# A change to a kernel

A Trainium2 kernel in raw Bass. Each change is traced through the code before it is run; then its result is given, and at the end why.

## The inputs

From the reference program:

~~~python
D_MODEL = 1024
BATCH = 1
SEQ = 512
DEPTH = 1
CHUNK = 64
EPS = 1e-6
ATTN_HEADS = 16
ATTN_KV_HEADS = 4
HEAD_DIM = 64
WINDOW = 128
WINDOW_CHUNKS = WINDOW // CHUNK
ROPE_THETA = 10000.0
Q_W = ATTN_HEADS * HEAD_DIM
KV_W = ATTN_KV_HEADS * HEAD_DIM
SSD_INNER = 2 * D_MODEL
SSD_HEAD_DIM = 64
SSD_HEADS = SSD_INNER // SSD_HEAD_DIM
SSD_GROUPS = 4
SSD_HPG = SSD_HEADS // SSD_GROUPS
SSD_STATE = 128
SSD_CONV = 4
BC_W = SSD_GROUPS * SSD_STATE
SSD_CONV_DIM = SSD_INNER + 2 * BC_W
D_FF = 2816
FFN_CONV = 3
IN_WIDTHS = (Q_W, KV_W, KV_W, SSD_INNER, SSD_CONV_DIM, SSD_HEADS, D_MODEL, D_MODEL)
D_IN = sum(IN_WIDTHS)
kernel_name = "hybrid_swa_sink_ssd_convffn_block"
_drawn_inputs = setup_inputs
def setup_inputs(seed: int = 0) -> dict:
    key = jax.random.key(seed)
    ks = jax.random.split(key, 24)
    nrm = lambda k, shape, scale: jax.random.normal(k, shape, jnp.float32) * scale
    gain = lambda k, n: 1.0 + nrm(k, (DEPTH, n), 0.05)
    dt0 = jnp.exp(jax.random.uniform(ks[6], (DEPTH, SSD_HEADS), jnp.float32,
                                     math.log(1e-3), math.log(1e-1)))
    offsets = jax.random.randint(ks[1], (BATCH, 1), 0, 4096, dtype=jnp.int32)
    return {
        "x": nrm(ks[0], (BATCH, SEQ, D_MODEL), 1.0),
        "positions": offsets + jnp.arange(SEQ, dtype=jnp.int32)[None, :],
        "mix_pre_norm": gain(ks[2], D_MODEL),
        "w_in": nrm(ks[3], (DEPTH, D_MODEL, D_IN), D_MODEL ** -0.5),
        "attn_sinks": nrm(ks[4], (DEPTH, ATTN_HEADS), 0.5),
        "ssd_conv_w": nrm(ks[5], (DEPTH, SSD_CONV, SSD_CONV_DIM), SSD_CONV ** -0.5),
        "ssd_conv_b": nrm(ks[7], (DEPTH, SSD_CONV_DIM), 0.02),
        "ssd_dt_bias": dt0 + jnp.log(-jnp.expm1(-dt0)),
        "ssd_a_log": jnp.log(jax.random.uniform(ks[8], (DEPTH, SSD_HEADS), jnp.float32, 1.0, 16.0)),
        "ssd_d": 1.0 + nrm(ks[9], (DEPTH, SSD_HEADS), 0.05),
        "ssd_norm": gain(ks[10], SSD_INNER),
        "w_attn_out": nrm(ks[11], (DEPTH, Q_W, D_MODEL), Q_W ** -0.5),
        "w_ssd_out": nrm(ks[12], (DEPTH, SSD_INNER, D_MODEL), SSD_INNER ** -0.5),
        "w_out": nrm(ks[13], (DEPTH, D_MODEL, D_MODEL), D_MODEL ** -0.5),
        "mix_post_norm": gain(ks[14], D_MODEL),
        "ffn_pre_norm": gain(ks[15], D_MODEL),
        "w_up": nrm(ks[16], (DEPTH, D_MODEL, 2 * D_FF), D_MODEL ** -0.5),
        "ffn_conv_w": nrm(ks[17], (DEPTH, FFN_CONV, 2 * D_FF), FFN_CONV ** -0.5),
        "ffn_conv_b": nrm(ks[18], (DEPTH, 2 * D_FF), 0.02),
        "w_down": nrm(ks[19], (DEPTH, D_FF, D_MODEL), D_FF ** -0.5),
        "ffn_post_norm": gain(ks[20], D_MODEL),
    }
def setup_inputs(seed=0):
    import zlib
    import numpy as np
    out = dict(_drawn_inputs(seed))
    spreads = {}
    factors = {'attn_sinks': 8.0, 'ffn_conv_b': 3.464}
    for name, (base, spread) in spreads.items():
        noise = np.random.default_rng([zlib.crc32(name.encode()), seed]).standard_normal(out[name].shape)
        drawn = base * np.exp(spread * noise) if base else spread * noise
        out[name] = __import__('jax').numpy.asarray(drawn.astype(out[name].dtype))
    for name, factor in factors.items():
        out[name] = (out[name] * factor).astype(out[name].dtype)
    return out
~~~

## The kernel

This version passes the check below. Parts that the changes do not touch are left out, as marked.

~~~python
from contextlib import ExitStack
import concourse.bass as bass
from concourse import mybir
F32 = mybir.dt.float32
F32R = mybir.dt.float32r
I32 = mybir.dt.int32
ALU = mybir.AluOpType
ACT = mybir.ActivationFunctionType
AX_X = mybir.AxisListType.X
P = 128
EPS = 1e-6
ROPE_THETA = 10000.0
# ... lines 13 to 16 left out
def hybrid_block(nc, x, positions, mix_pre_norm, w_in, attn_sinks, ssd_conv_w, ssd_conv_b, ssd_dt_bias,
                 ssd_a_log, ssd_d, ssd_norm, w_attn_out, w_ssd_out, w_out, mix_post_norm,
                 ffn_pre_norm, w_up, ffn_conv_w, ffn_conv_b, w_down, ffn_post_norm, out):
    S, D = x.shape[1], x.shape[2]
    NT, KD = S // P, D // P
    NG = 4
    HD, QH = 64, 4
    SH = 8
    QW, KW = QH * HD, HD
    XW = SH * HD
    BLK = 2048
    QKV = QW + 2 * KW
    NH = NG * SH
    QKV0 = QKV + NH
    HALF = HD // 2
    INNER, STATE_W = NG * XW, NG * P
# ... lines 33 to 39 left out
    C_GA = C_DT + NG * SH
# ... lines 41 to 44 left out
    KI = INNER // P
# ... lines 46 to 48 left out
    PER_G = 7
    NR1 = KI + KD + 2 * KF + FTAPS * 2 * KF - P
    N_C1 = PER_G * NG
# ... lines 52 to 59 left out
    with ctx:
        def sb(name, shape, dt=F32, where=ctx):
            return where.enter_context(nc.sbuf_tensor(name, shape, dt))
        def sem(name):
            return ctx.enter_context(nc.semaphore(name))
# ... lines 65 to 70 left out
        yT = sb("yT", [P, KI, S])
# ... lines 72 to 76 left out
        xin = yT[:, 0:8, :].rearrange("p a b -> p (a b)").rearrange("p (t d) -> p t d", t=NT)
        junk = yT[:, 8:16, :].rearrange("p a b -> p (a b)")
        gctx = ExitStack()
        hp = sb("hp", [P, 3, NG * SH], where=gctx)
        sinks = sb("sinks", [P, NG * QH], where=gctx)
        skip = sb("skip", [P, INNER // P], where=gctx)
        cosT = sb("cosT", [P, NT, HALF], where=gctx)
        sinT = sb("sinT", [P, NT, 2, HALF], where=gctx)
        tri = sb("tri", [P, P], where=gctx)
        above_f = sb("above_f", [P, P], where=gctx)
        qkv_sb = sb("qkv_sb", [P, NT, QKV0], where=gctx)
        qk_rot = sb("qk_rot", [P, NT, QW + 2 * KW], where=gctx)
        rtmp = sb("rtmp", [P, QW + KW], where=gctx)
        va = sb("va", [P, NT + 1, HD], where=gctx)
        qB = sb("qB", [P, QH, S], where=gctx)
        kB = sb("kB", [P, S], where=gctx)
        b_tok = sb("b_tok", [P, S], where=gctx)
        xdt = sb("xdt", [P, XW], where=gctx)
        conv = sb("conv", [P, 6, S], where=gctx)
# ... lines 96 to 104 stand in the diff
        ones = sb("ones", [P, P], where=gctx)
        sum_s = sb("sum_s", [P, NT, NH], where=gctx)
        adt = sb("adt", [P, NT * NH], where=gctx)
        dt_s = sb("dt_s", [P, NT, NH], where=gctx)
        dec = sb("dec", [P, 3, NT, NH], where=gctx)
        state = sb("state", [P, XW], where=gctx)
        xdtd = sb("xdtd", [P, XW], where=gctx)
        sm = sb("sm", [P, 4, QH], where=gctx)
        cb_m = qkv_sb[:, :, 0:P]
        dtw = decay_m[:, 0:6, :]
        sum_rows = decay_m[:, 6:8, :]
# ... lines 116 to 120 left out
        gctx.close()
        def two(v):
            return v.rearrange("p a b -> p (a b)")
        scale_of = conv[:, 0, :].rearrange("p (t c) -> p t c", t=NT)
# ... lines 125 to 129 left out
        work = yT[:, 8:16, :]
# ... lines 131 to 133 left out
        normw = oT[:, 0:4, :].rearrange("p a b -> p (a b)").rearrange("p (w d) -> p w d", w=2)
        ps = ctx.enter_context(nc.psum_tensor("ps", [P, 8, 512], F32))
        S_ = {}
        for name in (
            "x_in0", "x_in1", "x_in2", "x_in3", "consts_in", "par_in", "par2_in", "posT_ok", "pool_c", "loaded0", "loaded1", "hi_done", "lo_done", "blk_done",
            "band_zero", "dve_chain", "pool_chain", "xsq", "rstd", "xn", "xT_mm", "u_plain", "uhi_ok", "u_ok", "u2_ok", "parT_mm", "par_ok",
            "ang_ok", "rope_tab", "hp_ok",
# ... lines 141 to 147 stand in the diff
            "up_mm", "ftap", "fconv", "ftanh", "f_ok", "fhi_ok", "flo_ok", "fpar_ok", "dn_mm", "e_sq", "e_rstd", "e_ok", "stored",
        ):
            S_[name] = sem(name)
        s = S_
        loaded = [s["loaded0"], s["loaded1"]]
        x_in = [s[f"x_in{t}"] for t in range(NT)]
        block = ctx.enter_context(nc.Block())
        def bank(b, n=512):
            return ps[:, b, 0:n]
        def plain(t):
            return two(work[:, 2 * t:2 * t + 2, :]).rearrange("p (k c) -> p k c", k=KD)
        def tile_done(eng, G, f):
            if f % 2 == 0:
                eng.wait_ge(s["conv_mm"], G * 3 + (f // 2 + 1))
            else:
                eng.wait_ge(s["blk_done"], G * PER_G + (3 + f // 2))
# ... lines 164 to 168 left out
        sum_scr = nc.dram_tensor("sum_rows_scratch", (2, P, P), F32).ap()
        def conv_col(G, f):
            return G + INNER // P if f == 0 else G + (INNER + STATE_W) // P if f == 1 else G * 4 + f - 2
        def group_heads(G):
            return slice(G * SH, (G + 1) * SH)
        def qkv_width(G):
            return QKV if G else QKV0
        def loaded_by(i, q, per=PER_G):
            return 64 * (i * per + q // 2 + 1)
        @block.sync
        def _(sp):
            def put(n, pieces):
                if n >= 2:
                    sp.wait_ge(s["lo_done"], n - 1)
                for at, (dst, src) in enumerate(pieces):
                    share = 32 if len(pieces) == 3 and at == 0 else 16 if len(pieces) == 3 else 64 // len(pieces)
                    sp.dma_start(dst, src).then_inc(loaded[n % 2], share)
            def rows_of(w, k0, nk, c0, width):
                return w[k0 * P:(k0 + nk) * P, c0:c0 + width].rearrange("(k p) n -> p k n", p=P)
            for t in range(2):
                sp.dma_start(xin[:, t, :], x2[t * P:(t + 1) * P, :]).then_inc(x_in[t], 16)
            sp.dma_start(nrow[:, :], mix_pre_norm[0].rearrange("(t c) -> t c", c=P)).then_inc(s["par_in"], 16)
            sp.dma_start(posi[:, :], positions[0].rearrange("(t c) -> t c", c=P)).then_inc(s["par_in"], 16)
            def late_parameters():
                for k in range(TAPS):
                    sp.dma_start(prow[k * XT:(k + 1) * XT, 0, :], ssd_conv_w[0, k].rearrange("(t c) -> t c", c=P)).then_inc(s["par2_in"], 16)
                sp.dma_start(prow[TAPS * XT:NCP, 0, :], ssd_conv_b[0].rearrange("(t c) -> t c", c=P)).then_inc(s["par2_in"], 16)
                rows = ffn_conv_w[0].rearrange("k (t c) -> (k t) c", c=P)
                sp.dma_start(prow[:, 2, :], rows[0:P]).then_inc(s["par2_in"], 16)
                at = 0
                for v in (ssd_norm[0], ffn_pre_norm[0], ffn_conv_b[0]):
                    n = v.shape[0] // P
                    sp.dma_start(prow[at:at + n, 1, :], v.rearrange("(t c) -> t c", c=P)).then_inc(s["par2_in"], 16)
                    at += n
                sp.dma_start(prow[at:at + FTAPS * 2 * KF - P, 1, :], rows[P:]).then_inc(s["par2_in"], 16)
            def qkv_half(g, h):
                n = PER_G * g + h
                v = raw[n % 2][:, 0:4 * qkv_width(g)].rearrange("p (k n) -> p k n", k=4)
                put(n, [(v[:, :, 0:QW], rows_of(w_in, 4 * h, 4, g * QW, QW)),
                        (v[:, :, QW:QW + KW], rows_of(w_in, 4 * h, 4, C_K + g * KW, KW)),
                        (v[:, :, QW + KW:QKV], rows_of(w_in, 4 * h, 4, C_V + g * KW, KW))]
                    + ([(v[:, :, QKV:QKV0], rows_of(w_in, 4 * h, 4, C_DT, NH))] if g == 0 else []))
            def wide(sl):
                return raw[sl].rearrange("p (k n) -> p k n", k=KD)
            def sums_of(g, t):
                return sum_scr[:, t * NH + g * SH:t * NH + (g + 1) * SH, :].rearrange("a h l -> a (h l)")
            def spread_sums(g, t):
# ... lines 216 to 223 stand in the diff
                sp.wait_ge(s["roots_out"], 16 * (g + 1))
                sp.dma_start(conv[:, 3, :], root_scr[g].rearrange("p t -> (p t)").partition_broadcast(P)).then_inc(s["roots_in"], 16)
            qkv_half(0, 0)
            for t in range(2, NT):
                sp.dma_start(xin[:, t, :], x2[t * P:(t + 1) * P, :]).then_inc(x_in[t], 16)
            late_parameters()
            qkv_half(0, 1)
            for j, v in enumerate((ssd_dt_bias, ssd_a_log, ssd_d)):
                sp.dma_start(hp[:, j, :], v[0].partition_broadcast(P)).then_inc(s["consts_in"], 16)
            sp.dma_start(sinks[:, :], attn_sinks[0].partition_broadcast(P)).then_inc(s["consts_in"], 16)
            for g in range(NG):
                n = PER_G * g
# ... lines 236 to 238 left out
                for r in range(2):
                    put(n + 3 + r, [(wide((n + 3 + r) % 2), rows_of(w_in, 0, KD, C_X + g * XW + 256 * r, 256))])
# ... lines 241 to 244 left out
                for r in range(2):
                    put(n + 5 + r, [(wide((n + 5 + r) % 2), rows_of(w_in, 0, KD, C_Z + g * XW + 256 * r, 256))])
                    if r == 0 and g == 0:
                        sp.wait_ge(s["rows_ok"], 2)
                        sp.dma_start(sum_scr.rearrange("a r l -> r a l"), sum_rows).then_inc(s["rows_out"], 16)
                        sp.wait_ge(s["rows_out"], 16)
# ... lines 251 to 274 left out
            for b in range(KD // 2):
                put(N_D + b, [(raw[b % 2].rearrange("p (k n) -> p k n", k=2), rows_of(w_o, 2 * b, 2, 0, D))])
                if b == 0:
                    sp.wait_ge(s["split_lo"], KD + KI)
                    sp.dma_start(resid, x2.rearrange("(t p) d -> p t d", p=P)).then_inc(s["res_in"], 16)
                if b == KD // 2 - 1:
                    sp.wait_ge(s["mg_lo"], KD - 2)
                    sp.dma_start(normw[:, 0, :], mix_post_norm[0].partition_broadcast(P)).then_inc(s["res_in"], 16)
                    sp.dma_start(normw[:, 1, :], ffn_post_norm[0].partition_broadcast(P)).then_inc(s["res_in"], 16)
# ... lines 284 to 287 left out
            for t in range(NT - 1):
                sp.wait_ge(s["e_ok"], t + 1)
                sp.dma_start(out2[t * P:(t + 1) * P, :], two(work[:, 2 * t:2 * t + 2, :])).then_inc(s["stored"], 16)
            for h in range(2):
                sp.wait_ge(s["e_ok"], NT + h)
                sp.dma_start(out2[S - P:S, 512 * h:512 * h + 512], work[:, 2 * NT - 2 + h, :]).then_inc(s["stored"], 16)
            sp.wait_ge(s["stored"], 16 * (NT + 1))
        @block.gpsimd
        def _(pool):
# ... lines 297 to 305 left out
            for k in range(HALF):
                f = float(bass_f32_inverse(k, HD))
# ... lines 308 to 314 left out
            def inverse_root(dst, ssum, scale, done):
                pool.tensor_scalar(dst, ssum, scale, EPS, ALU.mult, ALU.add).then_inc(s["pool_c"], 1)
# ... lines 317 to 329 left out
            pool.memset(kB[0:HD, HD:P], 0.0).then_inc(s["band_zero"], 1)
            pool.wait_ge(s["band_zero"], 2)
            pool.memset(va[HD:P, 0, :], 0.0).then_inc(s["band_zero"], 1)
# ... lines 333 to 338 left out
            link(pool.tensor_tensor(r3(w0[:, 0:NA]), small[:, 12:16].unsqueeze(2).to_broadcast([P, NT, HALF]),
                                    inv[:, :].unsqueeze(1).to_broadcast([P, NT, HALF]), ALU.mult))
            link(pool.tensor_scalar(w1[:, 0:NA], w0[:, 0:NA], 1.0 / 6.283185307179586, MAGIC, ALU.mult, ALU.add))
            link(pool.tensor_scalar(w1[:, 0:NA], w1[:, 0:NA], -MAGIC, None, ALU.add))
            for c in TWO_PI:
                link(pool.tensor_scalar(w1[:, NA:2 * NA], w1[:, 0:NA], -c, None, ALU.mult))
                link(pool.tensor_tensor(w0[:, 0:NA], w0[:, 0:NA], w1[:, NA:2 * NA], ALU.add))
# ... lines 346 to 349 left out
            pool.tensor_scalar(w0[:, NA:2 * NA], w1[:, NA:2 * NA], -1.0, 1.5707963267948966, ALU.mult, ALU.add).then_inc(s["ang_ok"], 1)
            def root_y(G):
                pool.wait_ge(s["mean_ok"], G + 1)
                pool.wait_ge(s["roots_out"], 16 * G)
                link(pool.tensor_scalar(small[:, 20:24], small[:, 16:20], 4 * EPS, None, ALU.add))
                pool.tensor_tensor(small[:, 20:24], small[:, 20:24], small[:, 0:1].to_broadcast([P, NT]), ALU.pow).then_inc(s["root_ok"], 1)
            def group(G):
                if G:
                    root_y(G - 1)
                view = lambda b: b[:, :].rearrange("p (h d) -> p h d", h=SH)
                for t in range(NT - 1):
                    T = G * NT + t
                    pool.wait_ge(s["decay_ok"], 1)
                    pool.wait_ge(s["st_mm"], G * (NT - 1) + t)
# ... lines 364 to 379 stand in the diff
            for k in range(KD - 2):
                pool.wait_ge(s["mg_hi"], k + 1)
                pool.tensor_tensor(ulo[:, k, :], oT[:, k, :], uhi[:, k, :].bitcast(F32), ALU.subtract).then_inc(s["mg_lo"], 1)
            for name, t in (("d", 0), ("d", 1), ("h", 0), ("h", 1), ("d", 2), ("d", 3), ("h", 2), ("h", 3)):
                if name == "d":
                    pool.wait_ge(s["d_sq"], t + 1)
# ... lines 386 to 394 left out
            link(pool.tensor_scalar(small[:, c:c + 1], small[:, 39 + NT:40 + NT], 1.0 / D, EPS, ALU.mult, ALU.add))
            pool.wait_ge(s["e_sq"], NT + 1)
            link(pool.tensor_scalar(small[:, c:c + 1], small[:, 40 + NT:41 + NT], 1.0 / D, small[:, c:c + 1], ALU.mult, ALU.add))
            pool.tensor_tensor(small[:, c:c + 1], small[:, c:c + 1], small[:, 0:1], ALU.pow).then_inc(s["e_rstd"], 1)
        @block.scalar
        def _(act):
# ... lines 401 to 436 left out
            for h in range(2):
                rows = slice(h * HD, (h + 1) * HD)
                act.activation(skip[rows, :], hp[rows, 2, :].rearrange("p (f a) -> p f a", a=2)[:, :, h], ACT.Copy).then_inc(s["hp_ok"], 1)
            def mean_y(G):
                act.wait_ge(s["norm_mm"], G + 1)
                act.wait_ge(s["root_ok"], G)
                act.activation(small[:, 16:20], ps[:, 7, 0:NT], ACT.Copy, scale=1.0 / XW).then_inc(s["mean_ok"], 1)
            def square_y(G):
                for f in range(4):
                    act.wait_ge(s["gated"], G * 4 + f + 1)
                    act.activation(conv[:, 2 + f, :], yT[:, G * 4 + f, :], ACT.Square).then_inc(s["squared"], 1)
            def split_o(k):
                act.activation(rhi[:, KD + k, :], oT[:, k, :], ACT.Copy).then_inc(s["split_hi"], 1)
            def group(G):
                def hi_next(j, width=BLK):
                    q = PER_G * G + j + 1
                    hi(q % 2, 64 * (q // 2 + 1), G * PER_G + j, width)
                def tap(f):
                    tile_done(act, G, f)
                    at = conv_col(G, f)
                    act.activation(conv[:, f, :], bank(4 + f % 4), ACT.Identity, scale=cw[:, TAPS - 1, at:at + 1],
                                   bias=cw[:, TAPS, at:at + 1]).then_inc(s["tapped"], 1)
                def tanh(f):
                    act.wait_ge(s["conv_ok"], G * 6 + (f + 1))
                    act.activation(tanh_c[:, f % 2, :], conv[:, f, :], ACT.Tanh).then_inc(s["tanhed"], 1)
                def tok(f):
                    act.wait_ge(s["tok_mm"], G * 5 + (f + 1))
                    if f == 0:
                        act.activation(b_tok[:, :], bank(TOK_BANK[0]), ACT.Copy).then_inc(s["tok_sb"], 1)
                    else:
                        act.activation(x_tok[:, :, (f - 1) * P:f * P], bank(TOK_BANK[f]).rearrange("p (t c) -> p t c", t=NT),
                                       ACT.Copy).then_inc(s["tok_sb"], 1)
                def gains(t, half):
                    T = G * NT + t
                    if half == 0:
                        act.wait_ge(s["sums_in"], 16 * (T + 1))
                        act.wait_ge(s["decay_ok"], 1)
                        act.wait_ge(s["y_mm"], T)
                    for h in range(4 * half, 4 * half + 4):
                        at = G * SH + h
                        ins = act.activation(decay_m[:, h, :], sums_bc[:, h, :], ACT.Relu, scale=-1.0, bias=sum_s[:, t, at:at + 1])
                    ins.then_inc(s["fell"], 1)
                    if half:
                        for q in range(2):
                            act.wait_ge(s["fell"], 2 * T + q + 1)
                            m = decay_m[:, 4 * q:4 * q + 4, :]
                            act.activation(m, m, ACT.Exp, scale=-1.0).then_inc(s["lexp"], 1)
                def skip_x(f):
                    act.wait_ge(s["hp_ok"], 3)
                    act.wait_ge(s["tok_mm"], G * 5 + f + 2)
                    act.activation(conv[:, 2 + f, :], conv[:, 2 + f, :], ACT.Copy,
                                   scale=skip[:, G * 4 + f:G * 4 + f + 1]).then_inc(s["skip_ok"], 1)
# ... lines 489 to 492 left out
                for t in range(NT):
                    if t < NT - 1:
                        act.wait_ge(s["qkv_mm"], G * (NT - 1) + (t + 1))
                    else:
                        act.wait_ge(s["blk_done"], G * PER_G + 2)
                    if t == 0:
                        act.wait_ge(s["o_mm"], G * NT)
                    vc = slice(QW + KW, QW + 2 * KW)
                    act.activation(va[0:64, t, :], ps[0:64, t, vc], ACT.Copy).then_inc(s["va_ok"], 1)
                    act.activation(va[64:128, t + 1, :], ps[64:128, t, vc], ACT.Copy).then_inc(s["va_ok"], 1)
                    act.activation(qkv_sb[:, t, 0:qkv_width(G)], bank(t, qkv_width(G)), ACT.Copy).then_inc(s["qkv_sb"], 1)
                if G:
                    mean_y(G - 1)
                hi_next(2)
                act.wait_ge(s["y_mm"], G * NT)
                tap(0)
# ... lines 509 to 515 stand in the diff
                def halves(a):
                    return a.rearrange("p (t b c) -> p t b c", b=2, c=HD)
                act.wait_ge(s["band_zero"], 3)
                up_, dn_ = slice(0, HD), slice(HD, P)
                for j in range(2):
                    act.wait_ge(s["qkT_mm"], G * 3 + (j + 1))
                    for a, r in ((0, up_), (1, dn_)):
                        for b, d in ((0, up_), (1, dn_)):
                            ins = act.activation(halves(qB[d, 2 * j + a, :])[:, :, b, :], halves(ps[r, j, :])[:, :, b, :],
                                                 ACT.Copy, scale=HD ** -0.5)
# ... lines 526 to 535 left out
                if G == 0:
                    act.wait_ge(s["decay_mm"], 1)
                    rows = [ps[:, 3, j * P:(j + 1) * P] for j in range(4)]
                    act.activation(sum_rows[:, 0, :], rows[3], ACT.Copy).then_inc(s["rows_ok"], 1)
                    act.activation(sum_rows[:, 1, :], rows[3], ACT.Exp).then_inc(s["rows_ok"], 1)
# ... lines 541 to 556 left out
                for t in range(NT):
                    T = G * NT + t
                    def softmax_exp():
                        act.wait_ge(s["smx"], T + 1)
                        act.wait_ge(s["pT_mm"], T)
                        for h in range(QH):
                            act.activation(probs[:, h, :], ps[:, 4 + h // 2, (h % 2) * P:(h % 2 + 1) * P], ACT.Exp,
                                           bias=sm[:, 2, h:h + 1], accum_out=sm[:, 0, h:h + 1]).then_inc(s["sexp"], 1)
                        act.activation(sm[:, 3, :], sm[:, 3, :], ACT.Exp).then_inc(s["sexp"], 1)
                    def tanh_gate(f):
                        if f % 2 == 0:
                            act.wait_ge(s["z_mm"], G * 2 + f // 2 + 1)
                        else:
                            act.wait_ge(s["blk_done"], G * PER_G + 6 + f // 2)
                        if f < 2:
                            act.wait_ge(s["silu_ok"], G * 6 + 5 + f)
                        else:
                            act.wait_ge(s["zg_ok"], G * 4 + f - 1)
                        act.activation(tanh_c[:, f % 2, :], bank(f % 2), ACT.Tanh, scale=0.5).then_inc(s["ztanh"], 1)
# ... lines 576 to 593 left out
                    act.wait_ge(s["pT_mm"], T + 1)
                    act.activation(pT[:, :, :].rearrange("p h l -> p (h l)"), bank(4), ACT.Copy).then_inc(s["pT_sb"], 1)
                    if t < NT - 1:
                        gains(t + 1, 0)
                    act.wait_ge(s["o_mm"], T + 1)
                    act.activation(oT[:, bass.ds(G * 2, 2), t * P:(t + 1) * P],
                                   bank(6, 2 * P).rearrange("p (f c) -> p f c", f=2), ACT.Copy, scale=0.5).then_inc(s["o_sb"], 1)
# ... lines 601 to 608 left out
            def split_y(k):
                act.activation(rhi[:, Y_TILE[k], :], yT[:, k, :], ACT.Copy, scale=par[:, 1, SN + k:SN + k + 1]).then_inc(s["split_hi"], 1)
            def gates_a(i):
                n = i * 2 + N_C1
                for m in range(2):
# ... lines 614 to 618 left out
                    act.activation(tga[m], bank(m), ACT.Tanh, scale=0.5).then_inc(s["ga_tanh"], 1)
# ... lines 620 to 642 left out
            with act.Fori(0, NG // 2) as i:
                for q in range(6):
# ... lines 645 to 647 left out
                    if j == 0:
                        for m in range(2):
# ... lines 650 to 654 left out
                            act.activation(tga[m], bank(4 + m), ACT.Tanh, scale=0.5).then_inc(s["gb_tanh"], 1)
# ... lines 656 to 743 left out
        def _(dve):
# ... lines 745 to 749 left out
            def lo(sl, done, width=BLK, h=None, into=None):
                dve.wait_ge(s["hi_done"], done)
                h = whi[sl][:, 0:width] if h is None else h
                dve.tensor_tensor(wlo[sl][:, 0:width] if into is None else into, raw[sl][:, 0:width], h.bitcast(F32),
                                  ALU.subtract).then_inc(s["lo_done"], 1)
# ... lines 755 to 759 left out
            def weigh(t, turned, weight, done):
                dve.wait_ge(s[turned], t + 1)
                dve.tensor_tensor(plain(t), two(ps[:, 2 * t:2 * t + 2, :]).rearrange("p (k c) -> p k c", k=KD),
                                  weight.unsqueeze(2).to_broadcast([P, KD, P]), ALU.mult).then_inc(s[done], 1)
# ... lines 764 to 812 left out
            def finish_dt():
# ... lines 814 to 827 left out
                dve.tensor_tensor(b3(adt[:, :]), dt_s[:, :, :], hp[:, 1, :].unsqueeze(1).to_broadcast([P, NT, NH]), ALU.mult).then_inc(s["dt_ok"], 1)
            def gate_y(G):
                dve.wait_ge(s["zg_ok"], G * 4 + 4)
                dve.wait_ge(s["y_done"], G * NT + NT)
                for f in range(4):
                    y = yT[:, G * 4 + f, :]
                    dve.tensor_tensor(y, y, zg[:, f, :], ALU.mult).then_inc(s["gated"], 1)
            def sum_squares(G):
                dve.wait_ge(s["squared"], G * 4 + 4)
                for a, b in ((2, 3), (4, 5), (2, 4)):
                    ins = dve.tensor_tensor(conv[:, a, :], conv[:, a, :], conv[:, b, :], ALU.add)
                    if b != 4:
                        link(ins)
                    else:
                        ins.then_inc(s["sq_ok"], 1)
            def normalize(G):
                dve.wait_ge(s["roots_in"], 16 * (G + 1))
                roots = conv[:, 3, :].rearrange("p (c t) -> p t c", t=NT)
                for f in range(4):
                    y = yT[:, G * 4 + f, :]
                    y = y.rearrange("p (t c) -> p t c", t=NT)
                    dve.tensor_tensor(y, y, roots, ALU.mult).then_inc(s["yn_ok"], 1)
            def group(G):
                Q0 = PER_G * G
                sinkg = sinks[:, G * QH:(G + 1) * QH].rearrange("p (b a) -> p a b", a=2)
                def lo_next(j, width=BLK):
                    lo((Q0 + j + 1) % 2, G * PER_G + (j + 2), width)
                def taps(f):
                    dve.wait_ge(s["tapped"], G * 6 + (f + 1))
                    at = conv_col(G, f)
                    for k in range(TAPS - 2, -1, -1):
                        sh = TAPS - 1 - k
                        ins = dve.scalar_tensor_tensor(out=conv[:, f, sh:], in0=ps[:, 4 + f % 4, 0:S - sh],
                                                       scalar=cw[:, k, at:at + 1], in1=conv[:, f, sh:], op0=ALU.mult, op1=ALU.add)
# ... lines 862 to 865 left out
                def silu(f):
                    dve.wait_ge(s["tanhed"], G * 6 + (f + 1))
                    dve.scalar_tensor_tensor(out=conv[:, f, :], in0=tanh_c[:, f % 2, :], scalar=1.0, in1=conv[:, f, :],
                                             op0=ALU.add, op1=ALU.mult).then_inc(s["silu_ok"], 1)
# ... lines 870 to 872 left out
                for t in range(NT):
# ... lines 874 to 879 left out
                    cs = cosT[:, t, :].unsqueeze(1).unsqueeze(1).to_broadcast([P, QH + 1, 2, HALF])
                    link(dve.tensor_tensor(dst, src, cs, ALU.mult))
                    for r in range(2):
                        link(dve.tensor_tensor(tmp[:, :, r, :], src[:, :, 1 - r, :],
                                               sinT[:, t, r, :].unsqueeze(1).to_broadcast([P, QH + 1, HALF]), ALU.mult))
                    link(dve.tensor_tensor(qk_rot[:, t, 0:QW + KW], qk_rot[:, t, 0:QW + KW], rtmp[:, :], ALU.add))
# ... lines 886 to 903 left out
                taps(4)
                silu(3)
                taps(5)
                silu(4)
                silu(5)
                dve.wait_ge(s["cb_mm"], G + 1)
# ... lines 910 to 915 stand in the diff
                    def gate(f):
                        dve.wait_ge(s["ztanh"], G * 4 + f + 1)
                        dve.scalar_tensor_tensor(out=zg[:, f, :], in0=tanh_c[:, f % 2, :], scalar=1.0, in1=bank(f % 2),
                                                 op0=ALU.add, op1=ALU.mult).then_inc(s["zg_ok"], 1)
                    def masked_gains():
                        for q in range(2):
                            dve.wait_ge(s["lexp"], 2 * T + q + 1)
                            m = decay_m[:, 4 * q:4 * q + 4, :]
                            ins = dve.tensor_tensor(m, m, cb_m[:, t:t + 1, :].to_broadcast([P, 4, P]), ALU.mult)
                        ins.then_inc(s["m_ok"], 1)
                    def maximum():
                        dve.wait_ge(s["s_mm"], T + 1)
# ... lines 928 to 931 left out
                        link(dve.tensor_reduce(sm[:, 0, :].rearrange("p (a b) -> p a b", a=2), sc, AX_X, ALU.max))
                        link(dve.tensor_tensor(mx, sm[:, 0, :].rearrange("p (a b) -> p a b", a=2), sinkg, ALU.max))
                        link(dve.tensor_scalar(sm[:, 2, :], sm[:, 1, :], -1.0, None, ALU.mult))
                        dve.tensor_tensor(sm[:, 3, :].rearrange("p (a b) -> p a b", a=2), sinkg, mx, ALU.subtract).then_inc(s["smx"], 1)
                    def divide():
                        dve.wait_ge(s["sexp"], (T + 1) * (QH + 1))
# ... lines 938 to 943 stand in the diff
                            dve.wait_ge(s["tok_sb"], G * 5 + 5)
                        dve.tensor_tensor(h8(xdt[:, :]), h8(x_tok[:, t, :]), heads(dt_s[:, t, group_heads(G)], SH, HD), ALU.mult).then_inc(s["xdt_ok"], 1)
                    maximum()
                    if t == 0:
                        dve.wait_ge(s["cbm_ok"], G + 1)
                    masked_gains()
# ... lines 950 to 955 left out
                        lo_next(6, 4 * QKV if G < NG - 1 else BLK)
                    if t < NT - 1:
                        gate(t + 1)
                    else:
                        lo_next(7, 4 * QKV if G < NG - 1 else BLK)
                    if 0 < t < NT - 1:
# ... lines 962 to 974 stand in the diff
                if G < NG - 1:
                    gate_y(G)
            for G in range(NG):
                group(G)
            def split_o(at):
# ... lines 980 to 982 left out
            def split_y(k):
                dve.wait_ge(s["split_hi"], KD + k + 1)
                dve.scalar_tensor_tensor(out=rlo[:, Y_TILE[k], :], in0=yT[:, k, :], scalar=par[:, 1, k:k + 1],
                                         in1=rhi[:, Y_TILE[k], :].bitcast(F32), op0=ALU.mult, op1=ALU.subtract).then_inc(s["split_lo"], 1)
            def gate_a(i):
# ... lines 988 to 991 left out
                for m in range(2):
# ... lines 993 to 997 left out
                    dve.scalar_tensor_tensor(out=oT[:, i * 2 + m:i * 2 + m + 1, :], in0=gt[:, m:m + 1, :], scalar=1.0,
                                             in1=ps[:, 2 + m:3 + m, :], op0=ALU.add, op1=ALU.mult).then_inc(s["at_ok"], 1)
# ... lines 1000 to 1018 left out
            with dve.Fori(0, NG // 2) as i:
                links["n"], links["base"] = 0, i * 4 + before
                for q in range(6):
# ... lines 1022 to 1024 left out
                    if j == 2:
                        for m in range(2):
# ... lines 1027 to 1031 left out
                            link(dve.scalar_tensor_tensor(out=tga[m], in0=tga[m], scalar=1.0, in1=bank(6 + m),
                                                          op0=ALU.add, op1=ALU.mult))
                            o_ = oT[:, bass.ds(i * 4 + (2 * r + m), 1), :]
                            dve.tensor_tensor(o_, o_, gt[:, m:m + 1, :], ALU.add).then_inc(s["so_ok"], 1)
# ... lines 1036 to 1046 left out
            def residual(t):
                dve.wait_ge(s["d_rstd"], t + 1)
                dve.scalar_tensor_tensor(out=resid[:, t, :], in0=two(work[:, 2 * t:2 * t + 2, :]), scalar=small[:, 28 + t:29 + t],
                                         in1=resid[:, t, :], op0=ALU.mult, op1=ALU.add).then_inc(s["d_h"], 1)
# ... lines 1051 to 1108 left out
            for t in range(NT - 1):
# ... lines 1110 to 1113 left out
                dve.scalar_tensor_tensor(out=wt, in0=wt, scalar=small[:, 48 + t:49 + t], in1=resid[:, t, :],
                                         op0=ALU.mult, op1=ALU.add).then_inc(s["e_ok"], 1)
# ... lines 1116 to 1120 left out
            for h in range(2):
                dve.scalar_tensor_tensor(out=work[:, 2 * t + h, :], in0=work[:, 2 * t + h, :], scalar=small[:, 48 + t:49 + t],
                                         in1=resid[:, t, 512 * h:512 * h + 512], op0=ALU.mult, op1=ALU.add).then_inc(s["e_ok"], 1)
        @block.tensor
        def _(pe):
# ... lines 1126 to 1136 left out
            def tokens(o, ah, al, wh, wl, first, last):
                pe.matmul(o, ah, wh, start=first, stop=False)
                pe.matmul(o, al, wh, start=False, stop=False)
                return pe.matmul(o, ah, wl, start=False, stop=last)
# ... lines 1141 to 1146 left out
            def stream(n):
                for _ in range(n):
                    pe.matmul(bank(6, P), ones[:, :], ones[:, :], start=True, stop=True)
# ... lines 1150 to 1165 left out
            def first_block():
                wh, wl = (w[0][:, 0:4 * QKV0].rearrange("p (k n) -> p k n", k=4) for w in (whi, wlo))
                def tile(t):
                    return slice(t * P, (t + 1) * P)
                def rounded_rounded(t):
                    pe.wait_ge(s["uhi_ok"], t + 1)
                    for k in range(4):
                        pe.matmul(bank(t, QKV0), uhi[:, k, tile(t)], wh[:, k, :], start=k == 0, stop=False)
                def rest_rounded(t):
                    pe.wait_ge(s["u_ok"], t + 1)
                    for k in range(4):
                        pe.matmul(bank(t, QKV0), ulo[:, k, tile(t)], wh[:, k, :], start=False, stop=False)
                def rounded_rest(t):
                    for k in range(4):
                        ins = pe.matmul(bank(t, QKV0), uhi[:, k, tile(t)], wl[:, k, :], start=False, stop=False)
# ... lines 1181 to 1186 left out
                pe.wait_ge(s["lo_done"], 1)
# ... lines 1188 to 1200 left out
                pe.wait_ge(s["par2_in"], 16 * 10)
                pe.wait_ge(s["u_plain"], 2)
                pe.transpose(ps[:, 3, 0:NR1], prow[0:NR1, 1, :], ident[0:NR1, 0:NR1]).then_inc(s["parT_mm"], 1)
                pe.transpose(ps[:, 3, NR1:NR1 + P], prow[:, 2, :], ident[:, :]).then_inc(s["parT_mm"], 1)
                pe.transpose(ps[:, 3, NR1 + P:NR1 + P + NCP], prow[0:NCP, 0, :], ident[0:NCP, 0:NCP]).then_inc(s["parT_mm"], 1)
            stream(2)
# ... lines 1207 to 1226 stand in the diff
                    ins = pe.transpose(ps[:, 4, h * P:(h + 1) * P], probs[:, h, :], ident[:, :])
                ins.then_inc(s["pT_mm"], 1)
            def weigh_values(G, t):
                T = G * NT + t
                pe.wait_ge(s["pT_sb"], T + 1)
                pe.wait_ge(s["va_ok"], T * 2 + 2)
                if t:
                    pe.wait_ge(s["o_sb"], T)
                else:
                    pe.wait_ge(s["tok_sb"], G * 5 + 5)
                for half in (1, 0):
                    cols = slice(64 * half, 64 * half + 64)
                    v = qkv_sb[:, t, QW + KW:QW + 2 * KW] if half else va[:, t, :]
                    for a in range(2):
                        o = ps[64 * a:64 * a + 64, 6, 0:2 * P].rearrange("p (f c) -> p f c", f=2)[:, :, cols]
# ... lines 1242 to 1255 stand in the diff
                for t in range(NT):
                    ins = pe.matmul(ps[:, 7, t:t + 1], conv[:, 2, t * P:(t + 1) * P], ones[:, 0:1], start=True, stop=True)
                ins.then_inc(s["norm_mm"], 1)
            def group(G):
                Q0 = PER_G * G
                def block_ready(j):
                    pe.wait_ge(s["lo_done"], G * PER_G + (j + 1))
                    return (Q0 + j) % 2
                def before_tile(t):
                    if t == 0:
                        pe.wait_ge(s["zg_ok"], G * 4 - 1)
# ... lines 1267 to 1273 stand in the diff
                    if G == 0 and h == 0:
                        first_block()
                        continue
                    sl = block_ready(h)
                    wh, wl = (w[sl][:, 0:4 * qkv_width(G)].rearrange("p (k n) -> p k n", k=4) for w in (whi, wlo))
                    for t in range(NT):
                        c = slice(t * P, (t + 1) * P)
# ... lines 1281 to 1283 left out
                        for k in range(4):
                            ins = tokens(bank(t, qkv_width(G)), uhi[:, 4 * h + k, c], ulo[:, 4 * h + k, c], wh[:, k, :], wl[:, k, :],
# ... lines 1286 to 1299 left out
                def conv_tiles(j):
                    sl = block_ready(j)
                    for m in range(2):
                        f = 2 * (j - 2) + m
                        if f == 0:
                            pe.wait_ge(s["pT_sb"], G * NT)
                        elif f == 1:
                            pe.wait_ge(s["sexp"], G * NT * (QH + 1))
# ... lines 1308 to 1328 left out
                def tok(f):
                    pe.wait_ge(s["silu_ok"], G * 6 + (1 if f == 0 else f + 2))
# ... lines 1331 to 1338 left out
                    else:
                        pe.wait_ge(s["cbm_ok"], G + 1)
                    for t in range(NT):
                        ins = pe.transpose(ps[:, TOK_BANK[f], t * P:(t + 1) * P], conv[:, f + (f > 0), t * P:(t + 1) * P], ident[:, :])
                    ins.then_inc(s["tok_mm"], 1)
                def z_tile(f):
                    if f == 0:
                        pe.wait_ge(s["qkT_sb"], G * 3 + 1)
                    elif f == 1:
                        pe.wait_ge(s["tok_sb"], G * 5 + 2)
                    else:
                        pe.wait_ge(s["zg_ok"], G * 4 + f - 1)
                    sl = block_ready(5 + f // 2)
                    features(f % 2, sl, f % 2, u).then_inc(s["z_mm"] if f % 2 == 0 else s["blk_done"], 1)
                tok(0)
                tok(1)
                pe.wait_ge(s["silu_ok"], G * 6 + 2)
# ... lines 1356 to 1359 left out
                ins.then_inc(s["cb_mm"], 1)
                z_tile(0)
                for t in range(NT):
                    T = G * NT + t
                    c = slice(t * P, (t + 1) * P)
                    pe.wait_ge(s["qkT_sb"], G * 3 + 3)
                    if t:
                        pe.wait_ge(s["pT_sb"], T)
                        pe.wait_ge(s["sexp"], T * (QH + 1))
# ... lines 1369 to 1373 left out
                    ins.then_inc(s["s_mm"], 1)
# ... lines 1375 to 1377 left out
                    if t < NT - 1:
                        z_tile(t + 1)
                        pe.wait_ge(s["xdtd_ok"], G * (NT - 1) + t + 1)
                        if t:
                            pe.wait_ge(s["st_ok"], G * (NT - 1) + t)
                        else:
                            pe.wait_ge(s["tok_sb"], G * 5 + 5)
                        pe.matmul(bank(7), b_tok[:, c], xdtd[:, :], start=True, stop=True).then_inc(s["st_mm"], 1)
# ... lines 1386 to 1392 left out
            def gate_a(i, first=False):
                n = i * 2 + N_C1
                if first:
                    pe.wait_ge(s["zg_ok"], NG * 4)
                pe.wait_ge(s["lo_done"], n + 1)
# ... lines 1398 to 1406 left out
                pe.wait_ge(s["lo_done"], n + 2)
                pe.wait_ge(s["at_ok"], i * 2)
                if first:
                    pe.wait_ge(s["y_done"], NG * NT)
# ... lines 1411 to 1422 left out
            pe.wait_ge(s["sexp"], NG * NT * (QH + 1))
            pe.wait_ge(s["mean_ok"], NG)
            with pe.Fori(0, NG // 2) as i:
                for q in range(6):
                    r, j = divmod(q, 3)
                    pe.wait_ge(s["lo_done"], i * 6 + (N_C2 + q + 1))
# ... lines 1429 to 1442 left out
            def all_tokens(n, n0, acts_hi, acts_lo, tile_ok, bank_ok, done, between=lambda t, b: None):
# ... lines 1444 to 1453 left out
                def ready(b):
                    pe.wait_ge(s["lo_done"], n0 + b + 1)
# ... lines 1456 to 1495 left out
            for q in range(2):
                pe.wait_ge(s["lo_done"], N_E + q + 1)
# ... lines 1498 to 1506 left out
            def up(i):
                for q in range(2):
                    J = i * 2 + q
                    pe.wait_ge(s["lo_done"], J + (N_E + 1))
# ... lines 1511 to 1542 left out
~~~

## The check

Each version is built for the chip and then run in the instruction-level simulator with its race detector on. The run must end, and the outputs must be finite and agree with the reference within bounds. A version can fail by a data race, a semaphore race, a deadlock, NaN or inf, wrong values, a read of memory that it has not written, or a refusal by the build. The simulator fills memory that was never written with NaN and refuses most reads of bytes that still belong to an earlier tile.

## Change 1, to the kernel above

~~~diff
--- before.py
+++ after.py
@@ -96,9 +96,9 @@
         tanh_c = sb("tanh_c", [P, 2, S], where=gctx)
         x_tok = sb("x_tok", [P, NT, XW], where=gctx)
         decay_m = sb("decay_m", [P, SH, P], where=gctx)
-        c_dec = sb("c_dec", [P, SH, P], where=gctx)
+        from_st = sb("from_st", [P, 2 * XW], where=gctx)[:, 0:XW]
         sums_bc = sb("sums_bc", [P, SH, P], where=gctx)
-        grow_bc = sb("grow_bc", [P, SH, P], where=gctx)
+        grow_bc = sb("grow_bc", [P, 2, 4, P], where=gctx)
         probs = sb("probs", [P, QH, P], where=gctx)
         pT = sb("pT", [P, QH, P], where=gctx)
         zg = sb("zg", [P, 4, S], where=gctx)
@@ -141,7 +141,7 @@
             "qkv_mm", "qkv_sb", "roped", "va_ok", "dtabs", "dtexp", "dt_ok", "decay_mm", "decay_ok",
             "qkT_mm", "qkT_sb", "conv_mm", "tapped", "conv_ok", "tanhed", "silu_ok", "tok_mm", "tok_sb",
             "rows_ok", "rows_out", "sums_in", "grow_in", "fell", "lexp", "grown", "skip_ok", "cb_mm", "cbm_ok", "s_mm", "smx", "sexp", "p_ok", "z_mm", "ztanh", "zg_ok",
-            "m_ok", "pT_mm", "pT_sb", "off_mm", "scaled", "y_mm", "y_done", "xdt_ok", "xdtd_ok", "st_mm", "st_ok", "gated", "squared", "sq_ok",
+            "m_ok", "pT_mm", "pT_sb", "off_mm", "scaled", "y_part", "y_mm", "y_done", "xdt_ok", "xdtd_ok", "st_mm", "st_ok", "gated", "squared", "sq_ok",
             "norm_mm", "mean_ok", "root_ok", "roots_out", "roots_in", "yn_ok", "o_mm", "o_sb",
             "split_hi", "split_lo", "ga_mm", "ga_tanh", "at_mm", "at_ok", "gb_mm", "gb_tanh", "so_mm", "so_ok",
             "mg_hi", "mg_lo", "mg_lo2", "res_in", "out_mm", "d_sq", "d_rstd", "d_h", "h_sq", "h_rstd", "hn_ok", "hT_mm", "h_plain", "h_hi", "h_ok",
@@ -216,8 +216,12 @@
                 sp.wait_ge(s["fell"], 2 * (g * NT + t))
                 sp.dma_start(sums_bc[:, :, :].rearrange("p h l -> p (h l)"), sums_of(g, t)[0].partition_broadcast(P)).then_inc(s["sums_in"], 16)
             def spread_growth(g, t):
-                sp.wait_ge(s["grown"], g * (NT - 1) + t - 1)
-                sp.dma_start(grow_bc[:, :, :].rearrange("p h l -> p (h l)"), sums_of(g, t)[1].partition_broadcast(P)).then_inc(s["grow_in"], 16)
+                n = g * (NT - 1) + t - 1
+                if n > 1:
+                    sp.wait_ge(s["grown"], n - 1)
+                pairs = sum_scr[1, t * NH + g * SH:t * NH + (g + 1) * SH, :].rearrange("(f a) l -> a f l", a=2)
+                for a in range(2):
+                    sp.dma_start(grow_bc[a * HD:(a + 1) * HD, n % 2, :, :], pairs[a].partition_broadcast(HD)).then_inc(s["grow_in"], 16)
             def spread_roots(g):
                 sp.wait_ge(s["root_ok"], g + 1)
                 sp.dma_start(root_scr[g], small[:, 20:24]).then_inc(s["roots_out"], 16)
@@ -364,16 +368,6 @@
                     pool.wait_ge(s["xdt_ok"], T + 1)
                     pool.tensor_tensor(view(xdtd), view(xdt), dec[:, 0, t, group_heads(G)].unsqueeze(2).to_broadcast([P, SH, HD]),
                                        ALU.mult).then_inc(s["xdtd_ok"], 1)
-                    pool.wait_ge(s["grow_in"], 16 * (G * (NT - 1) + t + 1))
-                    pool.wait_ge(s["silu_ok"], G * 6 + 2)
-                    if t:
-                        pool.wait_ge(s["scaled"], G * (NT - 2) + t)
-                    else:
-                        pool.wait_ge(s["y_mm"], T)
-                        pool.wait_ge(s["lo_done"], G * PER_G + 7)
-                    pool.tensor_tensor(c_dec[:, :, :], grow_bc[:, :, :],
-                                       conv[:, 1, (t + 1) * P:(t + 2) * P].unsqueeze(1).to_broadcast([P, SH, P]),
-                                       ALU.mult).then_inc(s["grown"], 1)
             for G in range(NG):
                 group(G)
             root_y(NG - 1)
@@ -509,7 +503,7 @@
                 if G == 0:
                     act.wait_ge(s["dtabs"], 1)
                     act.activation(dtw[:, 2, :], dtw[:, 1, :], ACT.Exp, scale=-1.0).then_inc(s["dtexp"], 1)
-                act.wait_ge(s["grown"], G * (NT - 1))
+                act.wait_ge(s["off_mm"], G * (NT - 1))
                 tap(1)
                 tanh(0)
                 hi_next(3)
@@ -910,6 +904,7 @@
                 dve.tensor_tensor(cb_m, bank(6).rearrange("p (t l) -> p t l", t=NT), tri[:, :].unsqueeze(1).to_broadcast([P, NT, P]),
                                   ALU.mult).then_inc(s["cbm_ok"], 1)
                 h8 = lambda b: b.rearrange("p (h d) -> p h d", h=SH)
+                quarters = lambda b: b.rearrange("p (f l) -> p f l", f=4)
                 for t in range(NT):
                     T = G * NT + t
                     c = slice(t * P, (t + 1) * P)
@@ -938,6 +933,10 @@
                         link(dve.tensor_tensor(sm[:, 2, :], sm[:, 0, :], sm[:, 3, :], ALU.add))
                         link(dve.reciprocal(sm[:, 3, :], sm[:, 2, :]))
                         dve.tensor_tensor(probs[:, :, :], probs[:, :, :], heads(sm[:, 3, :], QH, P), ALU.mult).then_inc(s["p_ok"], 1)
+                    def grow(t):
+                        n = G * (NT - 1) + t
+                        dve.wait_ge(s["grow_in"], 32 * n)
+                        dve.tensor_tensor(quarters(from_st), quarters(bank(2)), grow_bc[:, (n - 1) % 2, :, :], ALU.mult).then_inc(s["grown"], 1)
                     def times_dt():
                         dve.wait_ge(s["y_mm"], T)
                         if t == 0:
@@ -962,13 +961,23 @@
                         dve.wait_ge(s["off_mm"], G * (NT - 1) + t)
                         dve.tensor_tensor(h8(state[:, :]), h8(state[:, :]), heads(dec[:, 2, t, group_heads(G)], SH, HD),
                                           ALU.mult).then_inc(s["scaled"], 1)
+                        grow(t)
                         dve.wait_ge(s["scaled"], G * (NT - 2) + t)
                         dve.wait_ge(s["st_mm"], G * (NT - 1) + (t + 1))
                         dve.tensor_tensor(state[:, :], state[:, :], bank(7), ALU.add).then_inc(s["st_ok"], 1)
+                    if t == NT - 1:
+                        dve.wait_ge(s["off_mm"], G * (NT - 1) + t)
+                        grow(t)
                     dve.wait_ge(s["y_mm"], T + 1)
                     dve.wait_ge(s["skip_ok"], G * 4 + 4)
-                    dve.tensor_tensor(yT[:, G * 4:G * 4 + 4, c], bank(2 + t % 2).rearrange("p (f c) -> p f c", f=4), conv[:, 2:6, c],
-                                      ALU.add).then_inc(s["y_done"], 1)
+                    y = yT[:, G * 4:G * 4 + 4, c]
+                    if t == 0:
+                        dve.tensor_tensor(y, quarters(bank(3)), conv[:, 2:6, c], ALU.add).then_inc(s["y_done"], 1)
+                    else:
+                        dve.tensor_tensor(y, quarters(bank(3)), conv[:, 2:6, c], ALU.add).then_inc(s["y_part"], 1)
+                        dve.wait_ge(s["y_part"], G * (NT - 1) + t)
+                        dve.wait_ge(s["grown"], G * (NT - 1) + t)
+                        dve.tensor_tensor(y, y, quarters(from_st), ALU.add).then_inc(s["y_done"], 1)
                     if t == 0:
                         dve.wait_ge(s["st_mm"], G * (NT - 1) + 1)
                         dve.tensor_copy(state[:, :], bank(7)).then_inc(s["st_ok"], 1)
@@ -1207,20 +1216,18 @@
             turn_x(0)
             turn_x(1)
             stream(3)
-            def products(G, t, weights, moving, first, last):
-                for h in range(SH):
-                    r = slice((h % 2) * HD, (h % 2 + 1) * HD)
-                    ins = pe.matmul(ps[r, 2 + t % 2, (h // 2) * P:(h // 2 + 1) * P], weights[:, h * HD:(h + 1) * HD],
-                                    moving[:, h, :], start=first if t == 0 else first and h < 2, stop=last if t == 0 else last and h >= SH - 2)
-                return ins
             def diagonal(G, t):
                 T = G * NT + t
                 pe.wait_ge(s["m_ok"], T + 1)
                 pe.wait_ge(s["xdt_ok"], T + 1)
+                pe.wait_ge(s["y_done"], T)
                 if t == 0:
-                    pe.wait_ge(s["y_done"], max(T - 1, 0))
-                    pe.wait_ge(s["tok_sb"], G * 5 + 1)
-                products(G, t, xdt, decay_m, t == 0, True).then_inc(s["y_mm"], 1)
+                    pe.wait_ge(s["tok_sb"], G * 5 + 3)
+                for h in range(SH):
+                    r = slice((h % 2) * HD, (h % 2 + 1) * HD)
+                    ins = pe.matmul(ps[r, 3, (h // 2) * P:(h // 2 + 1) * P], xdt[:, h * HD:(h + 1) * HD], decay_m[:, h, :],
+                                    start=True, stop=True)
+                ins.then_inc(s["y_mm"], 1)
             def turn_p(G, t):
                 pe.wait_ge(s["p_ok"], G * NT + t + 1)
                 for h in range(QH):
@@ -1242,14 +1249,14 @@
                         ins = pe.matmul(o, v, pT[:, 2 * a:2 * a + 2, cols], start=True, stop=True)
                 ins.then_inc(s["o_mm"], 1)
             def from_state(G, t):
-                T = G * NT + t
                 pe.wait_ge(s["st_ok"], G * (NT - 1) + t)
-                pe.wait_ge(s["grown"], G * (NT - 1) + t)
-                if T > 1:
-                    pe.wait_ge(s["y_done"], T - 1)
+                pe.wait_ge(s["grown"], G * (NT - 1) + t - 1)
                 if t == 1:
-                    pe.wait_ge(s["tok_sb"], G * 5 + 3)
-                products(G, t, state, c_dec, True, False).then_inc(s["off_mm"], 1)
+                    pe.wait_ge(s["tok_sb"], G * 5 + 1)
+                for f in range(4):
+                    c = slice(f * P, (f + 1) * P)
+                    ins = pe.matmul(ps[:, 2, c], state[:, c], conv[:, 1, t * P:(t + 1) * P], start=True, stop=True)
+                ins.then_inc(s["off_mm"], 1)
             def norm_sums(G):
                 pe.wait_ge(s["sq_ok"], G + 1)
                 pe.wait_ge(s["st_ok"], (G + 1) * (NT - 1))
@@ -1267,7 +1274,7 @@
                     elif t == 1:
                         pe.wait_ge(s["zg_ok"], G * 4)
                     elif t == 2:
-                        pe.wait_ge(s["y_done"], G * NT - 1)
+                        pe.wait_ge(s["grown"], G * (NT - 1))
                     else:
                         pe.wait_ge(s["y_done"], G * NT)
                 for h in range(2):
~~~

### Trace

1. The diff, hunk by hunk.
 - Buffers: `c_dec` [P, 8, 128] goes. `from_st` is the first 512 columns of a [P, 1024] tensor, so the same bytes are allocated. `grow_bc` becomes [P, 2, 4, 128], also the same size.
 - Semaphores: `y_part` is new.
 - `spread_growth`: two DMAs of 64 partitions each, slot `n % 2`, both on `grow_in`, with the wait on `grown` loosened.
 - Pool: the `c_dec` product goes, with its waits on `grow_in`, `silu_ok`, `scaled`, `y_mm` and `lo_done`.
 - Scalar: `tap(1)` waits on `off_mm` instead of `grown`.
 - Vector: `quarters`, `grow(t)`, and a two-step y sum from banks 3 and 2.
 - Tensor: `diagonal` always writes bank 3; `from_state` writes bank 2 with four matmuls. Their waits and `before_tile(2)` change.

2. Shapes of the growth DMA. `sum_scr[1, 8 rows, :]` rearranged `"(f a) l -> a f l"` gives pairs [2, 4, 128]. `pairs[a].partition_broadcast(HD)` is [64, 4, 128], and the destination `grow_bc[a*64:(a+1)*64, n%2]` is [64, 4, 128]. Partition half a of quarter f holds head 2f + a. The last dimension is contiguous, and source and destination agree.

3. Does the matmul layout agree? `state[:, c]` with c = f*128..f*128+127 holds heads 2f and 2f+1, 64 columns each. The output puts head 2f on partitions 0..63 and 2f+1 on 64..127, columns f*128 on. `diagonal` uses the same placement through `r` and `h // 2`. The scale exp(sum) depends on head and column l only, so multiplying after the product equals scaling C before it. The algebra holds.

4. Accumulation flags. Each matmul in both functions has `start=True, stop=True`. The Trainium skill's PSUM page says a first matmul clears bits over the bank and quadrants but leaves data, so a later quarter does not harm earlier columns, as nothing accumulates afterwards. This closes.

5. Operands. `grow` reads bank 2 and SBUF `grow_bc`; the y sum reads bank 3 and SBUF `conv`; the last add reads SBUF only. Each Vector instruction has at most one PSUM input, and the SBUF output is fp32. All start at partition 0.

6. Bank 3. T = 0: `y_done >= 0` and `tok_sb >= 3`. T = 1: `y_done >= 1`, incremented after bank 3 was read. For t = 1..3 `y_done` follows the `y_part` add on the same queue, and that add is waited for explicitly. T = 4 waits `y_done >= 4`. The old waits of the first bank 2 and bank 3 users, +1 and +3, swapped places with the banks.

7. Bank 2. `from_state(0, 1)` waits `st_ok >= 1`, `grown >= 0`, `tok_sb >= 1`. t = 2 waits `grown >= 1`; t = 3 waits `grown >= 2`. The next group's qkv tile 2 waits `grown >= 3`, the last read of bank 2 in group 0. Tile 3 waits `y_done >= 4`. Both closed.

8. Does `conv[:, 1]` survive until read? `tap(1)` of group 1 waits `off_mm >= 3`, and off_mm is now incremented by the last matmul that reads C. The first read follows PE's own `silu_ok >= G*6 + 2` before the C·B product. Closed.

9. `from_st` on the Vector engine. `grow(1)` writes and increments `grown` to 1; the final add waits `grown >= 1` and `y_part >= 1`. At t = 2 the next `grow` overwrites after the add that read it, behind the `link` waits of `maximum` and `divide`. At t = 3 `grow(3)` runs after `off_mm >= 3`. Read-after-write is guarded. The removed pool wait on `lo_done` guarded a write that is gone; whether another view lies over the allocation is in omitted lines.

10. `grow_bc` slot reuse. n = 0 and n = 1 issue with no wait on `grown`. n = 2 waits `grown >= 1`, so slot 0 was consumed. n = 3 waits `grown >= 2`, so slot 1 was consumed. The bytes are protected against overwrite.

11. Can the wait on arrival be met by other increments? For n = 0 two DMAs add 32 to `grow_in`; for n = 1 two more add 32. The reader of n = 0 is `dve.wait_ge(s["grow_in"], 32 * n)` with 32. Previously n = 1 was issued only after `grown >= 1`, hence after n = 0 had landed and been read. As far as the printed lines show, both can now be in flight. With 20 engine increments from n = 0 and 12 from n = 1, the count is 32 while part of slot 0 is stale or unwritten. The DMA page of the Trainium skill describes this very case: two DMAs in flight on one semaphore, and completion that is not FIFO even per issuing engine.

12. Does another wait order n = 1 after n = 0 landed? The call sites are left out. The likely neighbour is `spread_sums(g, t)`, waiting `fell >= 2*(g*NT + t)`. For t = 2 that is 4, meaning `gains(1)` finished, which needs `y_mm >= 1`, the diagonal of tile 0. Even a sums load for t = 3 needs fell 6, `y_mm >= 2`, `y_done >= 1`, still only tile 0's sum. None of these needs `grown >= 1`. Weight loads wait on `lo_done`, whose placement relative to the growth loads is omitted.

13. Same question in the middle: n = 2 waits `grown >= 1`, which proves n = 0 landed, not n = 1. The wait for 64 by `grow(2)` can then be filled by n = 2's increments. Across groups, n = 3 follows the next group's weight loads, probably long after n = 2. The exposed pairs are inside a group.

14. Weighing. Layout, banks, operand rules and buffer reuse close. The open fault is `grow_in`: one counter for two slots in flight, where `loaded0` and `loaded1` split theirs by parity. No printed wait separates the loads. The forecast is a semaphore race on `grow_in`, with the omitted call sites as the remaining doubt; stale growth data would be its consequence.

Verdict before the run: it fails with a semaphore race (chance of passing: 14 in 100).

### Result

The version failed with a semaphore race.

~~~text
SemaphoreRace: DVE (I-2230) waits for semaphore $151 grow_in >= 64, which can be met by SP (I-110) (incremented it to 48), SP (I-111) (incremented it to 64) and also by SP (I-115) (incremented it to 80), SP (I-116) (incremented it to 96): on hardware the wait may pass after either.
~~~

## Trying a fix

Step 13 found it: DVE (I-2230) is `grow(2)` in group 0 waiting for 64; SP (I-110) and SP (I-111) are the n = 1 loads, SP (I-115) and SP (I-116) those of n = 2. A repair must give each `grow_bc` slot its own counter.

~~~diff
--- before.py
+++ after.py
@@ -141,5 +141,5 @@
             "qkv_mm", "qkv_sb", "roped", "va_ok", "dtabs", "dtexp", "dt_ok", "decay_mm", "decay_ok",
             "qkT_mm", "qkT_sb", "conv_mm", "tapped", "conv_ok", "tanhed", "silu_ok", "tok_mm", "tok_sb",
-            "rows_ok", "rows_out", "sums_in", "grow_in", "fell", "lexp", "grown", "skip_ok", "cb_mm", "cbm_ok", "s_mm", "smx", "sexp", "p_ok", "z_mm", "ztanh", "zg_ok",
+            "rows_ok", "rows_out", "sums_in", "grow_in0", "grow_in1", "fell", "lexp", "grown", "skip_ok", "cb_mm", "cbm_ok", "s_mm", "smx", "sexp", "p_ok", "z_mm", "ztanh", "zg_ok",
             "m_ok", "pT_mm", "pT_sb", "off_mm", "scaled", "y_part", "y_mm", "y_done", "xdt_ok", "xdtd_ok", "st_mm", "st_ok", "gated", "squared", "sq_ok",
             "norm_mm", "mean_ok", "root_ok", "roots_out", "roots_in", "yn_ok", "o_mm", "o_sb",
@@ -222,5 +222,5 @@
                 pairs = sum_scr[1, t * NH + g * SH:t * NH + (g + 1) * SH, :].rearrange("(f a) l -> a f l", a=2)
                 for a in range(2):
-                    sp.dma_start(grow_bc[a * HD:(a + 1) * HD, n % 2, :, :], pairs[a].partition_broadcast(HD)).then_inc(s["grow_in"], 16)
+                    sp.dma_start(grow_bc[a * HD:(a + 1) * HD, n % 2, :, :], pairs[a].partition_broadcast(HD)).then_inc(s[f"grow_in{n % 2}"], 16)
             def spread_roots(g):
                 sp.wait_ge(s["root_ok"], g + 1)
@@ -936,5 +936,5 @@
                     def grow(t):
                         n = G * (NT - 1) + t
-                        dve.wait_ge(s["grow_in"], 32 * n)
+                        dve.wait_ge(s[f"grow_in{(n - 1) % 2}"], 32 * ((n + 1) // 2))
                         dve.tensor_tensor(quarters(from_st), quarters(bank(2)), grow_bc[:, (n - 1) % 2, :, :], ALU.mult).then_inc(s["grown"], 1)
                     def times_dt():
~~~

Loads n and n + 2 share a counter, and n + 2 is issued only after `grown >= n + 1`, hence after the wait that counted load n. The waits run 32, 32, 64, 64, up to 192 on each counter, matching two increments of 16 per load. One semaphore is added; the printed names stay under the 256 on the core, of which some are reserved. The remaining risk is a second fault in bank or buffer ordering resting on left-out call sites, which seems small. Chance of passing: 85 in 100.

The patched version passed the check.

The run confirms the patch for this check; it was not run on a chip. It cures the fault: consecutive loads may still overlap, and only one more semaphore is spent. The cause's "A repair must give each `grow_bc` slot its own counter" is too strong: holding each load until the one before it has landed would also do, at the price of that overlap. The printed lines show no other place to mend.

## Why change 1 failed

The rule comes from the message and the Trainium skill's DMA page: loads in flight together must not share a semaphore when a wait is meant for the earlier one alone. Before the change, `sp.wait_ge(s["grown"], g * (NT - 1) + t - 1)` let each load start only after the previous one was used. By that page a chip would be harmed too: `grow(2)` could read unlanded bytes of slot 1.

The trace in hindsight. Step 11 decided it in general, and step 13 named the reported pair. Step 11's own example, the wait for 32 with 20 + 12 increments, is not the pair named; the left-out call sites likely order it, or the report merely fell elsewhere.

Step 14's "No printed wait separates the loads" is too wide: `sp.wait_ge(s["grown"], n - 1)` separates load n from load n - 2; only consecutive loads are open. Step 12's choice of neighbour and step 13's sentence on loads across groups rested on left-out call sites, and "probably long after" was a guess. Step 13's pair inside a group rested on the printed wait for `grown`; that no left-out wait orders the pair is shown only by the message. Step 13's "which proves n = 0 landed" does not sit with step 11: it holds only if n = 1's increments cannot fill the wait for 32, and that rests on the left-out call sites. The patched version settles step 9's doubt about the `lo_done` wait for this check.

To carry over. When a wait that kept one DMA behind another is loosened, look at each wait that counts the earlier DMA. Where such a wait is meant for the earlier DMA alone, the later DMA's increments on the same semaphore must be ordered after that wait or after the increments that it counts. A semaphore for each slot gives this where a slot's next load waits for the slot's reader; the wait values must then be recounted.
